# A change to a kernel

A Trainium2 kernel in raw Bass. Each change is traced through the code before it is run; then its result is given, and at the end why.

## The inputs

From the reference program:

~~~python
D_MODEL = 1024
BATCH = 1
SEQ = 512
DEPTH = 1
N_HEADS = 16
HEAD_DIM = D_MODEL // N_HEADS
N_MIXERS = 2
CHUNK = 64
LEFT_CHUNKS = 8
BAND = (LEFT_CHUNKS + 1) * CHUNK
REL_CLIP = 128
N_REL = (CHUNK - 1) + REL_CLIP + 1
Q_BLOCK = 128
D_FF = int(math.ceil(D_MODEL * 8 / 3 / 256) * 256)
N_A_LAYERS = (DEPTH + N_MIXERS - 1) // N_MIXERS
RMS_EPS = 1e-6
N_BRANCH = 4
BRANCH_WIDTH = 512
EPS = 1e-6
GM_GROUPS = 4
GM_CHUNK = 128
GM_GROUP_DIM = BRANCH_WIDTH // GM_GROUPS
DSA_HEADS = 4
DSA_HEAD_DIM = BRANCH_WIDTH // DSA_HEADS
DSA_LATENT = 128
IDX_HEADS = 4
IDX_DIM = 64
TOPK_MAX = 256
CONV_WIDTH = 3
FOX_HEADS = 4
FOX_HEAD_DIM = BRANCH_WIDTH // FOX_HEADS
W = BRANCH_WIDTH
IN_SPLITS = (
    W, W, W,
    W, DSA_LATENT, IDX_HEADS * IDX_DIM, IDX_DIM, IDX_HEADS, W,
    W, W, W, W,
    W, W, W, FOX_HEADS, W,
    N_BRANCH * D_MODEL,
)
IN_WIDTH = sum(IN_SPLITS)
_drawn_inputs = setup_inputs
def setup_inputs(seed=0):
    out = dict(first_inputs(seed))
    for name, value in second_inputs(seed + 1).items():
        if name != "x":
            out[name + "_2"] = value
    return out
def setup_inputs(seed=0):
    import zlib
    import numpy as np
    out = dict(_drawn_inputs(seed))
    spreads = {}
    factors = {'g_post_mix': 3.314,
     'g_pre_ffn': 3.199,
     'g_post_ffn': 4.819,
     'norm_g_2': 4.023,
     'gm_ln_g_2': 28.183,
     'gm_ln_b_2': 64.0,
     'gm_b_s_2': 6.193,
     'dsa_kv_g_2': 22.882,
     'dsa_w_uk_2': 4.159,
     'fox_b_f_2': 50.424}
    for name, (base, spread) in spreads.items():
        noise = np.random.default_rng([zlib.crc32(name.encode()), seed]).standard_normal(out[name].shape)
        drawn = base * np.exp(spread * noise) if base else spread * noise
        out[name] = __import__('jax').numpy.asarray(drawn.astype(out[name].dtype))
    for name, factor in factors.items():
        out[name] = (out[name] * factor).astype(out[name].dtype)
    return out
~~~

## The kernel

This version passes the check below. Parts that the changes do not touch are left out, as marked.

~~~python
from contextlib import ExitStack
import numpy as np
import concourse.bass as bass
from concourse import mybir
F32 = mybir.dt.float32
F32R = mybir.dt.float32r
ACT = mybir.ActivationFunctionType
ALU = mybir.AluOpType
AX_X = mybir.AxisListType.X
P = 128
S = 512
TT = S // P
D = 1024
KD = D // P
# ... lines 15 to 20 left out
GU = (8, 8, 6)
QUADS = 2
QK2 = GU[0] // 2
ST = S // 2
W = 512
KW = W // P
# ... lines 27 to 34 left out
BLK = 2048
RING = 2
PARTS = 4
# ... lines 38 to 44 left out
    _at += _width
IN_W = _at
LAST_AT = 384
ORDER = "adcb"
# ... lines 49 to 58 stand in the diff
def plan():
    first, use, done, n, e, open_blocks = {}, {}, [], 0, 0, 0
    def add(name, blocks, uses):
        nonlocal n, e, open_blocks
        first[name], use[name] = n, e
        for i in range(blocks):
            token = uses == TT and blocks == 2 and name not in FEATURE_MAJOR
            if uses % blocks or (token and i < blocks - 1):
                open_blocks += 1
                done.append(("w_used", open_blocks))
            else:
                done.append(("bank_full", e + uses * (i + 1) // blocks))
        if done[-1][0] == "w_used":
            open_blocks -= 1
            done[-1] = ("bank_full", e + uses)
# ... lines 74 to 94 left out
    add("qi", 1, 2)
    add("a_uz", 4, 8)
    add("d_q", 2, 4)
    add("d_k", 2, 4)
    add("d_v", 2, TT)
    add("d_z", 2, 4)
    add("c", 8, 16)
    add("b_q", 2, 4)
    add("b_z", 2, 4)
    for br in ORDER:
        for half in range(2):
            add(f"gate_{br}{half}", 2, 4)
            add(f"branch_{br}{half}", 1, 4)
    for h in range(2):
        add(f"out{h}", 2, TT)
    return first, use, done
FIRST, USE, DONE = plan()
N_OPERANDS = len(DONE)
# ... lines 113 to 130 stand in the diff
            b += 1
        else:
            loaded(b, ordinary % RING)
            ordinary += 1
            b += 1
    split_at, last = {}, {}
    for b in range(N_OPERANDS):
        split_at[b] = RING if b == FIRST["a_v"][0] else (b - (b > FIRST["a_v"][0])) % RING
# ... lines 139 to 145 stand in the diff
U_FOX = HEADS * TT
U_DSA = U_FOX + BH * TT
N_UNITS = len(UNITS)
# ... lines 149 to 164 left out
def build(nc, dram, out):
    ctx = ExitStack()
    with ctx:
        def sb(name, shape, dt=F32):
            return ctx.enter_context(nc.sbuf_tensor(name, shape, dt))
        def sem(name):
            return ctx.enter_context(nc.semaphore(name))
# ... lines 172 to 179 left out
        with nc.sbuf_tensor("act_f32", [P, 2, 3 * KW, S], F32) as act_f32, nc.sbuf_tensor("arena_r", [P, 13576], F32R) as arena_r:
            pass
        act_hi = sb("act_hi", [P, 3 * KW, S], F32R)
# ... lines 183 to 222 left out
        m_sb = view(0, TT, D)
# ... lines 224 to 228 left out
        w_raw = [w_ring[0][:, :], w_ring[1][:, :], view(9216, BLK), view(9216 + BLK, BLK)]
        even, odd = g_first[:, 0:S], g_first[:, S:2 * S]
        sums = {n: g_post[:, ST * i:ST * i + ST] for i, n in enumerate(("s3", "s1", "s2", "s4"))}
        lhs_raw = {"a11": even[:, 0:ST], "a12": odd[:, 0:ST], "a22": odd[:, ST:S], **sums}
        s4_place = [arena_r[:, 4096 + QK2 * ST * i:4096 + QK2 * ST * (i + 1)].rearrange("p (c s) -> p c s", s=ST) for i in range(2)]
        lhs_hi, lhs_lo = ({n: part[:, 2 * i:2 * i + 2, :].rearrange("p c (x s) -> p (c x) s", s=ST)
                           for i, n in enumerate(("a12", "a22", "s3", "a11", "s1", "s2"))} for part in (act_hi, act_lo))
        lhs_hi["s4"], lhs_lo["s4"] = s4_place
        w_hi, w_lo = ([*ring, part[:, 6:6 + KW, :].rearrange("p c s -> p (c s)")] for ring, part in ((w_hi, act_hi), (w_lo, act_lo)))
        p1_kept, p5_kept = view(6144, 2, S), view(8192, 2, S)
        m11_second, m12_second, m22_second, m21_second = (act_f32[:, i, j:j + 2, :] for i, j in ((0, 10), (0, 6), (0, 8), (1, 6)))
        av = view(0, TT, W)
        a_mix = view(2048, KW, S)
        a_sz = view(4096, 2, S)
        a_y = view(4096 + 2 * S, 2, S)
        qi_st, ki_st, ki_rest = act_hi[:, KW:KW + IDX_H, :], act_hi[:, 2 * KW, :], act_lo[:, 2 * KW, :]
        a_ws = view(6144 + 3 * S, KW, P)
# ... lines 246 to 271 left out
        slot = {br: i % 3 for i, br in enumerate(ORDER)}
# ... lines 273 to 276 left out
        bank = [ctx.enter_context(nc.psum_tensor(f"bank{i}", [P, S], F32)) for i in range(4)]
# ... lines 278 to 284 left out
        w_loaded = [sem(f"w_loaded{i}") for i in range(4)]
        w_half = [sem(f"w_half{i}") for i in range(RING)]
        first_gain = sem("first_gain")
        w_rounded, w_split, w_used = sem("w_rounded"), sem("w_split"), sem("w_used")
        bank_full = sem("bank_full")
        bank_free = [sem(f"bank_free{i}") for i in range(4)]
# ... lines 291 to 304 left out
        sc_ready, sc_free, part_done, s_ready = sem("sc_ready"), sem("sc_free"), sem("part_done"), sem("s_ready")
        max_ready, p_ready, rinv_ready, pn_ready = sem("max_ready"), sem("p_ready"), sem("rinv_ready"), sem("pn_ready")
        tp_ready, pT_ready, pv_done = sem("tp_ready"), sem("pT_ready"), sem("pv_done")
# ... lines 308 to 314 stand in the diff
        c_copied, wi_ready, f_abs, f_exp, f_log, f_ls = (sem(n) for n in ("c_copied", "wi_ready", "f_abs", "f_exp", "f_log", "f_ls"))
        c_ready, prep_ready, prep_free = sem("c_ready"), sem("prep_ready"), sem("prep_free")
        score_added, score_masked, topk_step = sem("score_added"), sem("score_masked"), sem("topk_step")
# ... lines 318 to 326 left out
        def freed(e):
            return bank_free[e % 4], e // 4 + 1
# ... lines 329 to 333 left out
        def quad_drained(f, i):
            where = QUAD_BANK[i]
# ... lines 336 to 350 left out
        stream = dram["weights"]
        out_rows = out.rearrange("(t p) d -> p t d", p=P)
        pre_use = {"pre0": 0, "pre1": 1, "pre2": 2}
        def half_at(name, t, j):
            return FIRST_HALVES.index((t, j)) if name == "pre0" else 2 * (TT * pre_use[name] + t) + j
# ... lines 356 to 366 left out
        @block.sync
        def _(sp):
            def load(b):
# ... lines 370 to 378 stand in the diff
                for o in range(b, end):
                    load(o)
# ... lines 381 to 393 stand in the diff
            sp.dma_start(x_sb[:, 0, :], x_tok[:, 0, :]).then_inc(x_tile[0], 16)
            def first_block(b):
                for h, what in ((0, w_half[b]), (1, w_loaded[b])):
                    part = slice(BLK // 2 * h, BLK // 2 * h + BLK // 2)
                    sp.dma_start(w_ring[b][:, part], stream[b, :, part]).then_inc(what, 16)
# ... lines 399 to 409 left out
            for i in range(HEADS // QK_HEADS):
# ... lines 411 to 417 left out
                load(FIRST[f"qk{i}"] + 3)
# ... lines 419 to 421 left out
            for f in range(QUADS):
                loads(FIRST[f"gu{f}"], FIRST[f"quad{f}"])
                load_quad(f)
            loads(FIRST["gu2"], FIRST["gu2"] + 2)
            sp.wait_ge(lhs_split, len(LHS) * QK2 * QUADS)
# ... lines 427 to 433 stand in the diff
            sp.dma_start(g_post[:, W:2 * W], dram["ln_b"].partition_broadcast(P)).then_inc(gpost_loaded, 16)
            sp.dma_start(a_bs, dram["gm_b"].partition_broadcast(P)).then_inc(aconst_loaded, 16)
            sp.dma_start(a_ws, dram["gm_wT"]).then_inc(aconst_loaded, 16)
# ... lines 437 to 455 left out
            for t in range(TT):
                sp.wait_ge(out_b_ready, t + 1)
                sp.dma_start(out_tok[:, t, out_cut(t):D], m_sb[:, t, out_cut(t):D]).then_inc(out_stored, 16)
            sp.wait_ge(out_stored, 2 * 16 * TT)
        @block.gpsimd
        def _(pool):
# ... lines 462 to 474 left out
                        nc.gpsimd.tensor_tensor(rstd[:, n:n + 1], var[:, n:n + 1], minus_half[:, :], ALU.pow).then_inc(rstd_done, 1)
            reciprocal_roots("pre0")
            for h in range(HEADS):
# ... lines 478 to 483 stand in the diff
            pool.wait_ge(tri_made, 1)
            nc.gpsimd.affine_select(out=tri[:, 0:P], in_=tri[:, 0:P], compare_op=ALU.is_ge, fill=0.0, base=0,
                                    pattern=[[1, P]], channel_multiplier=-1).then_inc(tri_made, 1)
# ... lines 487 to 497 left out
        def _(act):
            def split_parts(b):
                if b >= N_OPERANDS:
                    return
                if b >= RING:
# ... lines 503 to 510 stand in the diff
                        act.wait_ge(folded, 8 * (QUADS + 1))
                for i in range(PARTS):
                    if b < RING and i in (0, PARTS // 2):
                        act.wait_ge(w_loaded[b] if i else w_half[b], 16)
                    cols = part_columns(i)
                    nc.scalar.activation(w_hi[SPLIT_AT[b]][:, cols], w_raw[SLOT[b]][:, cols], ACT.Copy).then_inc(w_rounded, 1)
                    yield
            def split(b):
                step(split_parts(b), PARTS)
            def read_out(dst, e, func=ACT.Copy):
                act.wait_ge(bank_full, e + 1)
                nc.scalar.activation(dst, bank[e % 4][:, :], func).then_inc(bank_free[e % 4], 1)
            def sum_squares(name, t, src, place=None):
# ... lines 524 to 526 left out
                nc.scalar.activation(junk[:, 0:src.shape[-1]] if place is None else place, src, ACT.Square,
# ... lines 528 to 572 left out
            def attention(lo, hi, o_done):
                for i in range(lo, hi + 7):
# ... lines 575 to 598 left out
                    if lo <= i - 3 < hi:
# ... lines 600 to 608 left out
                        else:
                            act.wait_ge(pv_done, u - t - TT + t // 2 * 2 + 2)
                            place = pair_pT[t // 2][:, 0:2 * nk].rearrange("p (j s) -> p j s", s=2 * P)
# ... lines 612 to 651 left out
            def queries_out(i):
                e = USE[f"qk{i}"] + 1
                for c in range(2):
                    act.wait_ge(bank_full, e + 1)
                    nc.scalar.activation(q_st[i % 2][pair[c], c, :], bank[e % 4][pair[c], :], ACT.Copy, scale=HD ** -0.5).then_inc(q_rounded, 1)
                    yield
            def keys_out(i):
                e = USE[f"qk{i}"]
                for c in range(2):
                    act.wait_ge(bank_full, e + 1)
                    nc.scalar.activation(k_st[i % 2][pair[c], c, :], bank[e % 4][pair[c], :], ACT.Copy).then_inc(k_rounded, 1)
# ... lines 663 to 687 left out
            def round_lhs(f, p, *names):
                for name in names:
                    if name in sums:
                        act.wait_ge(x_summed, 4 * (QK2 * f + p) + 1 + ("s3", "s1", "s2", "s4").index(name))
                    nc.scalar.activation(lhs_hi[name][:, p, :], lhs_raw[name], ACT.Copy).then_inc(lhs_rounded, 1)
            def gated_pair(f, p):
# ... lines 694 to 698 left out
                round_lhs(f, p, "a11", "s3")
# ... lines 700 to 702 left out
                round_lhs(f, p, "s1")
                if p == QK2 - 1:
                    split(b + 3)
                    round_lhs(f, p, "s2", "s4", "a12", "a22")
                else:
                    round_lhs(f, p, "s2", "s4", "a12", "a22")
                    split(b + 3)
            def quad_out(f, i, dst):
                for r in range(2):
                    act.wait_ge(quad_full, 2 * quad_at(f, i) + r + 1)
                    nc.scalar.activation(dst[:, r, :], quad_bank[QUAD_BANK[i]][r][:, :], ACT.Copy).then_inc(quad_free[QUAD_BANK[i]][r], 1)
            for f in range(QUADS):
# ... lines 715 to 733 stand in the diff
            for i in range(GU[QUADS]):
                b, e = FIRST[f"gu{QUADS}"] + i, USE[f"gu{QUADS}"] + 2 * i
                if i >= 2:
# ... lines 737 to 740 left out
                if i < GU[QUADS] - 1:
# ... lines 742 to 745 left out
            for t in range(TT):
                act.wait_ge(*freed(USE["down0"] + t))
                sum_squares("post2a", t, m_sb[:, t, 0:W])
# ... lines 749 to 753 left out
            for t in range(TT):
# ... lines 755 to 758 left out
                nc.scalar.activation(av[:, t, :], bank[e % 4][:, :], ACT.Copy, accum_out=mean[:, t:t + 1]).then_inc(bank_free[e % 4], 1)
# ... lines 760 to 779 left out
            for c in range(2):
                e = USE["qi"] + c
                act.wait_ge(bank_full, e + 1)
                for p in range(2):
                    nc.scalar.activation(qi_st[pair[p], 2 * c + p, :], bank[e % 4][pair[p], :], ACT.Copy).then_inc(qi_rounded, 1)
            split(FIRST["qi"] + 2)
            def round_y(br, j, src):
                act.wait_ge(y_ready[br], j + 1)
                nc.scalar.activation(y_hi[slot[br]][:, j, :], src, ACT.Copy).then_inc(y_rounded[br], 1)
# ... lines 789 to 837 left out
            def fox_out(u):
                if u % TT == TT - 1:
                    h = (u - U_FOX) // TT
                    act.wait_ge(o_free, O_FOX + h + 1)
                    nc.scalar.activation(y_hi[slot["d"]][:, h, :], sz[:, h, :], ACT.Copy).then_inc(y_rounded["d"], 1)
# ... lines 843 to 905 left out
            for j in range(KW):
                act.wait_ge(o_free, O_DSA + j + 1)
                nc.scalar.activation(y_hi[slot["b"]][:, j, :], sz[:, j, :], ACT.Copy).then_inc(y_rounded["b"], 1)
# ... lines 909 to 911 left out
            for h in range(2):
                split(FIRST[f"out{h}"] + 2)
                split(FIRST[f"out{h}"] + 3)
                for t in range(TT):
# ... lines 916 to 922 left out
                    if h == 1:
# ... lines 924 to 926 left out
                        part = slice(0, out_cut(t))
# ... lines 928 to 931 left out
        def _(dve):
# ... lines 933 to 941 left out
            def split(b):
                step(split_parts(b), PARTS)
# ... lines 944 to 963 left out
            def scale_first(t, h):
                part = slice(W * h, W * h + W)
# ... lines 966 to 975 left out
            def split_xT(name, t, js=(0, 1)):
                for j in js:
                    q = half_at(name, t, j)
                    dve.wait_ge(xT_rounded, q + 1)
                    part = (slice(None), slice(4 * j, 4 * j + 4), slice(P * t, P * t + P))
                    nc.vector.tensor_tensor(xT_lo[part], xp[q % 4][:, :].rearrange("p (c s) -> p c s", s=P), xT_hi[part].bitcast(F32),
                                            ALU.subtract).then_inc(xT_split, 1)
            def norms(r, src, add_b, gain_b, early, late=None):
                post, pre = f"post{r}", f"pre{r}"
                def update(t):
                    scale_rows(x_sb[:, t, :], src[:, t, :], post, t, x_sb[:, t, :], ALU.add).then_inc(x_updated, 1)
# ... lines 987 to 1052 left out
            def attention(lo, hi, o_done, o_done_early=None):
                for i in range(lo, hi + 7):
# ... lines 1055 to 1057 left out
                    if i < hi:
# ... lines 1059 to 1061 left out
                        if kind == "fox":
                            dve.wait_ge(sc_free, i - U_FOX + 1)
                            dve.wait_ge(cum_loaded, 16)
                            nc.vector.tensor_tensor(s, s, negcumk[:, h, 0:nk], ALU.add).then_inc(part_done, 1)
                            dve.wait_ge(part_done, i - U_FOX + 1)
                            nc.vector.tensor_tensor(s[:, nk - P:nk], s[:, nk - P:nk], cmask[:, :], ALU.add).then_inc(s_ready, 1)
# ... lines 1068 to 1078 left out
                        if kind == "dsa":
                            nc.vector.scalar_tensor_tensor(out=s, in0=sc[i % 2][:, 0:nk], scalar=BD ** -0.5,
                                                           in1=cmask[:, :] if t == 0 else sel[t], op0=ALU.mult,
                                                           op1=ALU.add).then_inc(s_ready, 1)
# ... lines 1083 to 1086 left out
                    if lo <= i - 1 < hi:
# ... lines 1088 to 1092 left out
                        nc.vector.tensor_scalar(s_ring[:, u % 4, 0:nk], s_ring[:, u % 4, 0:nk], rinv[:, u % 4:u % 4 + 1], None,
                                                ALU.mult).then_inc(pn_ready, 1)
# ... lines 1095 to 1119 left out
            def pair_out(u):
                if u % (2 * TT) == 2 * TT - 1:
                    hp = u // (2 * TT)
                    dve.wait_ge(o_rounded, hp + 1)
                    nc.vector.tensor_tensor(oT_lo[:, hp, :], ob[:, :], oT_hi[:, hp, :].bitcast(F32), ALU.subtract).then_inc(o_free, 1)
            def queries_split(i):
                e, q = USE[f"qk{i}"] + 1, q_st[i % 2]
                for c in range(2):
                    dve.wait_ge(q_rounded, 2 * i + c + 1)
                    nc.vector.scalar_tensor_tensor(out=q[pair[1 - c], c, :], in0=bank[e % 4][pair[c], :], scalar=HD ** -0.5,
                                                   in1=q[pair[c], c, :].bitcast(F32), op0=ALU.mult, op1=ALU.subtract)\
                        .then_inc(bank_free[e % 4] if c else first_split, 1)
                    yield
            def keys_split(i):
                e, k = USE[f"qk{i}"], k_st[i % 2]
                for c in range(2):
                    dve.wait_ge(k_rounded, 2 * i + c + 1)
                    nc.vector.tensor_tensor(k_lo[i % 2][c][pair[c], :], bank[e % 4][pair[c], :], k[pair[c], c, :].bitcast(F32), ALU.subtract)\
                        .then_inc(bank_free[e % 4] if c else k_split, 1)
# ... lines 1139 to 1151 left out
            def gain_wo(h, t):
# ... lines 1153 to 1155 left out
                part = slice(W * h, W * h + W)
                nc.vector.tensor_tensor(m_sb[:, t, part], bank[e % 4][:, :], g_post[:, part], ALU.mult).then_inc(bank_free[e % 4], 1)
# ... lines 1158 to 1161 left out
            step(parts, PARTS)
# ... lines 1163 to 1166 left out
            norms(1, m_sb, lambda t: None, lambda t: gain_wo(1, t), FIRST["wo1"] + 2, FIRST["wo1"] + 3)
            def add_down(h, t):
                e = USE[f"down{h}"] + t
# ... lines 1170 to 1176 stand in the diff
                part = slice(W * h, W * h + W)
                nc.vector.tensor_tensor(m_gained[:, t, part], m_sb[:, t, part], g_post[:, part], ALU.mult).then_inc(gained, 1)
                dve.wait_ge(gained, TT * h + t + 1)
            def split_lhs(f, p, *names):
                for name in names:
                    dve.wait_ge(lhs_rounded, lhs_at(f, p, name))
                    nc.vector.tensor_tensor(lhs_lo[name][:, p, :], lhs_raw[name], lhs_hi[name][:, p, :].bitcast(F32), ALU.subtract).then_inc(lhs_split, 1)
            def gated(e, place, silu):
                dve.wait_ge(*freed(e))
                dve.wait_ge(bank_full, e + 2)
                nc.vector.tensor_tensor(place, silu, bank[(e + 1) % 4][:, :], ALU.mult).then_inc(bank_free[(e + 1) % 4], 1)
                dve.wait_ge(*freed(e + 1))
            def gated_pair(f, p, folds):
                b, e = FIRST[f"gu{f}"] + 2 * p, USE[f"gu{f}"] + 4 * p
                n = 4 * (QK2 * f + p)
                step(folds, 1)
                gated(e, even, sg[:, 0, :])
                nc.vector.tensor_tensor(sums["s3"], even[:, 0:ST], even[:, ST:S], ALU.subtract).then_inc(x_summed, 1)
# ... lines 1195 to 1235 stand in the diff
                if count > 2:
                    dve.wait_ge(folded, count - 2)
                nc.vector.tensor_tensor(dst, dst, src, ALU.add).then_inc(folded, 1)
            def folds_of(f):
                n = 8 * f
                for r in range(2):
                    m12, m21, m22 = m_sb[:, r, W:2 * W], m_sb[:, 2 + r, 0:W], m_sb[:, 2 + r, W:2 * W]
                    fold(m22, p5_kept[:, r, :], n + 1, (f, SUM_1, r), (f, SUM_3, r))
                    fold(m21, p1_kept[:, r, :], n + 2, (f, WHOLE, r), (f, SUM_4, r))
                    yield
                    fold(m12, p1_kept[:, r, :], n + 3, (f, PLAIN_22, r))
# ... lines 1247 to 1249 left out
            def second_folds():
                n = 8 * QUADS
                for dst, src, which in ((m_sb[:, 0:2, 0:W], m11_second, PLAIN_21), (m_sb[:, 0:2, W:2 * W], m12_second, PLAIN_22),
                                        (m_sb[:, 2:4, 0:W], m21_second, SUM_4), (m_sb[:, 2:4, W:2 * W], m22_second, SUM_3)):
                    for r in range(2):
                        n += 1
                        fold(dst[:, r, :], src[:, r, :], n, (1, which, r))
                    yield
            def add_p3(f):
                place = m12_second if f else m_sb[:, 0:2, W:2 * W]
                for r in range(2):
                    dve.wait_ge(quad_free[QUAD_BANK[SUM_2]][r], quad_drained(f, SUM_2))
                    dve.wait_ge(quad_full, 2 * quad_at(f, PLAIN_22) + r + 1)
                    nc.vector.tensor_tensor(place[:, r, :], place[:, r, :], quad_bank[2][r][:, :], ALU.add).then_inc(quad_free[2][r], 1)
            folds = iter(())
            for f in range(QUADS):
# ... lines 1266 to 1279 stand in the diff
            step(folds, 1)
            step(folds, 2)
            step(folds, 1)
            seconds = second_folds()
            for i in range(GU[QUADS]):
                gated(USE[f"gu{QUADS}"] + 2 * i, a_sb[:, i % 2, :], sg[:, i % 2, :])
                dve.wait_ge(act_rounded, i + 1)
                nc.vector.tensor_tensor(act_lo[:, i, :], a_sb[:, i % 2, :], act_hi[:, i, :].bitcast(F32), ALU.subtract).then_inc(act_split, 1)
                if i < GU[QUADS] - 1:
                    split(FIRST[f"gu{QUADS}"] + i + 2)
# ... lines 1290 to 1301 left out
            for t in range(TT):
# ... lines 1303 to 1305 left out
                nc.vector.tensor_scalar(mean[:, t:t + 1], mean[:, t:t + 1], 1.0 / W, None, ALU.mult).then_inc(mean_ready, 1)
                dve.wait_ge(mean_ready, t + 1)
                nc.vector.tensor_scalar(av[:, t, :], av[:, t, :], mean[:, t:t + 1], None, ALU.subtract).then_inc(av_centred, 1)
# ... lines 1309 to 1312 left out
            for t in range(TT):
                e = USE["cwf"] + t
                dve.wait_ge(c_copied, t + 1)
                nc.vector.tensor_scalar(wi[:, t, :], bank[e % 4][:, P + IDX_D:P + IDX_D + IDX_H], IDX_H ** -0.5, None, ALU.mult).then_inc(wi_ready, 1)
                nc.vector.tensor_tensor(fb[:, t, :], bank[e % 4][:, P + IDX_D + IDX_H:P + IDX_D + IDX_H + BH], bf[:, :], ALU.add)\
                    .then_inc(bank_free[e % 4], 1)
# ... lines 1319 to 1321 left out
            nc.vector.scalar_tensor_tensor(out=fna[:, :, :], in0=fb[:, :, :], scalar=-1.0, in1=fb[:, :, :], op0=ALU.mult, op1=ALU.min).then_inc(f_abs, 1)
# ... lines 1323 to 1328 left out
            for t in range(TT):
                scale_rows(av[:, t, :], av[:, t, :], "ln", t, g_post[:, 0:W]).then_inc(ln_scaled, 1)
                dve.wait_ge(ln_scaled, t + 1)
                nc.vector.tensor_tensor(av[:, t, :], av[:, t, :], g_post[:, W:2 * W], ALU.add).then_inc(ln_done, 1)
            dve.wait_ge(f_log, 1)
            nc.vector.scalar_tensor_tensor(out=ls[:, :, :], in0=fb[:, :, :], scalar=0.0, in1=fl[:, :, :], op0=ALU.min, op1=ALU.subtract).then_inc(f_ls, 1)
            for c in range(2):
# ... lines 1336 to 1340 left out
                last.then_inc(bank_free[e % 4], 1)
            dve.wait_ge(aconst_loaded, 32)
            for g in range(KW):
                n = PREP_MIX + g
                dve.wait_ge(prep_ready, n + 1)
                nc.vector.tensor_tensor(a_mix[:, g, :].rearrange("p (c t) -> p c t", t=P), sc[n % 2][:, :].rearrange("p (c t) -> p c t", t=P),
                                        a_bs[:, g:g + 1, :].broadcast_to([P, TT, P]), ALU.add).then_inc(prep_free, 1)
            split(FIRST["qi"] + 2)
            dve.wait_ge(ki_rounded, 1)
            nc.vector.tensor_tensor(ki_rest, sc[PREP_KI % 2][:, :], ki_st.bitcast(F32), ALU.subtract).then_inc(prep_free, 1)
            def small_products():
                dve.wait_ge(wi_ready, TT)
                for t in range(1, TT):
                    for h in range(IDX_H):
# ... lines 1355 to 1357 left out
                        if h == 0:
                            ins = nc.vector.tensor_scalar(sel[t], r, wi[:, t, h:h + 1], None, ALU.mult)
                        else:
                            dve.wait_ge(score_added, j)
                            ins = nc.vector.scalar_tensor_tensor(out=sel[t], in0=r, scalar=wi[:, t, h:h + 1], in1=sel[t], op0=ALU.mult, op1=ALU.add)
                        ins.then_inc(score_added, 1)
                        yield
            def split_y(br, j, src):
                dve.wait_ge(y_rounded[br], j + 1)
                nc.vector.tensor_tensor(y_lo[slot[br]][:, j, :], src, y_hi[slot[br]][:, j, :].bitcast(F32), ALU.subtract).then_inc(y_split[br], 1)
            small = small_products()
            for j in range(KW):
# ... lines 1370 to 1373 left out
                nc.vector.tensor_tensor(a_mix[:, j, :], a_mix[:, j, :], bank[e % 4][:, :], ALU.mult).then_inc(bank_free[e % 4], 1)
# ... lines 1375 to 1378 left out
                nc.vector.tensor_tensor(a_y[:, j % 2, :], a_mix[:, j, :], a_sz[:, j % 2, :], ALU.mult).then_inc(y_ready["a"], 1)
                split_y("a", j, a_y[:, j % 2, :])
                split(FIRST["a_uz"] + j + 2)
            def selection():
                n = 0
                for t in range(1, TT):
                    dve.wait_ge(score_masked, t)
                    for r in range(TOPK // 8):
# ... lines 1387 to 1392 left out
                        if r == TOPK // 8 - 1:
                            nc.vector.tensor_scalar(sel[t], sel[t], TAKEN, NEG, ALU.not_equal, ALU.mult).then_inc(topk_step, 1)
# ... lines 1395 to 1401 left out
            def fox_out(u):
                if u % TT == TT - 1:
# ... lines 1404 to 1408 left out
                    nc.vector.tensor_tensor(sz[:, h, :], ob[:, :], sz[:, h, :], ALU.mult).then_inc(o_free, 1)
# ... lines 1410 to 1415 left out
            def convolution():
                def gate(j):
# ... lines 1418 to 1420 left out
                    nc.vector.tensor_tensor(c_acc, c_acc, bank[(e + 2) % 4][:, :], ALU.mult).then_inc(bank_free[(e + 2) % 4], 1)
# ... lines 1422 to 1424 left out
                    nc.vector.tensor_tensor(c_acc, c_acc, c_sz, ALU.mult).then_inc(y_ready["c"], 1)
# ... lines 1426 to 1429 left out
                for j in range(KW):
# ... lines 1431 to 1437 left out
                    nc.vector.tensor_tensor(c_y[:, 2:2 + S], c_y[:, 2:2 + S], bank[(e + 1) % 4][:, :], ALU.mult).then_inc(bank_free[(e + 1) % 4], 1)
# ... lines 1439 to 1442 left out
                    nc.vector.tensor_scalar(c_acc, c_y[:, 0:S], convw[:, j, 0:1], None, ALU.mult).then_inc(conv_step, 1)
                    yield
                    for i in (1, 2):
                        dve.wait_ge(conv_step, 3 * j + i)
                        nc.vector.scalar_tensor_tensor(out=c_acc, in0=c_y[:, i:i + S], scalar=convw[:, j, i:i + 1], in1=c_acc, op0=ALU.mult,
                                                       op1=ALU.add).then_inc(conv_step, 1)
# ... lines 1449 to 1461 left out
            def dsa_out(u):
                if u % TT == TT - 1:
# ... lines 1464 to 1468 left out
                    nc.vector.tensor_tensor(sz[:, h, :], ob[:, :], sz[:, h, :], ALU.mult).then_inc(o_free, 1)
# ... lines 1470 to 1500 left out
            def add_out(h, t):
                e = USE[f"out{h}"] + t
                dve.wait_ge(bank_full, e + 1)
                place = x_sb[:, t, W * h:W * h + W]
# ... lines 1505 to 1510 left out
            def scale_out(t, products):
# ... lines 1512 to 1514 left out
                part = slice(out_cut(t), D)
# ... lines 1516 to 1547 left out
        def _(pe):
# ... lines 1549 to 1573 left out
            def token_major(first, e, counts, wid, lhs_hi, lhs_lo, before=None, after=None, order=None, rest_last={}):
                blocks = first if isinstance(first, tuple) else tuple(range(first, first + len(counts)))
                total = sum(counts)
                for i, t, *some in order or [(i, t) for i in range(len(counts)) for t in range(TT)]:
# ... lines 1578 to 1583 left out
                    for k in ks:
                        if t == 0:
                            pe.wait_ge(w_split, PARTS * b + (k + 1 if kc <= PARTS else PARTS))
                        at = BLK // max(kc, KD // 2) * k
# ... lines 1588 to 1601 left out
                    if (i, t) in rest_last:
                        rest_last[i, t]()
                        for k in ks:
                            at = BLK // max(kc, KD // 2) * k
# ... lines 1606 to 1676 left out
            def attention(lo, hi, operands, group, begin, finish, joined=None):
                for i in range(lo, hi + 7):
# ... lines 1679 to 1705 left out
                    if not joined and lo <= i - 5 < hi and UNITS[i - 5][2] % 2:
# ... lines 1707 to 1712 left out
                        for j in range(t + 1):
                            first = max(j, t - 1)
                            at = P * (2 * j + first - t + 1)
# ... lines 1716 to 1738 left out
            def mha_values(g, key_tiles):
# ... lines 1740 to 1744 left out
                for j in key_tiles:
                    for c in range(QK_HEADS):
                        h = QK_HEADS * g + c
                        at = head_pT_at[h % 3] + S * j
# ... lines 1749 to 1751 left out
            for i in range(HEADS // QK_HEADS):
                at = (((), ()), (MHA_FIRST_AT, MHA_AT), (MHA_AT, MHA_AT))[min(i, 2)]
# ... lines 1754 to 1769 left out
            for half in range(2):
                tok = slice(S // 2 * half, S // 2 * half + S // 2)
                for i in range(2):
# ... lines 1773 to 1778 left out
                    for c in range(2):
                        if half == 0:
                            open_bank(e + c)
                        at = ((), (((3,), (0,))[c]))[i] if half == 0 else ()
                        feature_chunk(b, e + c, c, KD, xT_hi, xT_lo, tok, full=half == 1, steps=last_tiles, at=at,
                                      arriving=half == 0 and c == 0)
            def quad(f):
                b = FIRST[f"quad{f}"]
                last_uses = USE[f"gu{f + 1}"] - 4
                for i, name in enumerate(LHS):
                    o, where = b + i, QUAD_BANK[i]
# ... lines 1790 to 1926 left out
            for part in range(2):
                e = USE["out1"] + TT - 1 + part
                open_bank(e)
                for k in range(KD):
                    b, at = FIRST["out1"] + k // KW, W * (k % KW) + W // 2 * part
# ... lines 1932 to 1935 left out
def pack_rows(w, rows, cols):
    part = w[rows][:, cols].reshape(-1, P, len(cols)).transpose(1, 0, 2)
# ... lines 1938 to 1941 left out
def weight_stream(a):
# ... lines 1943 to 1956 left out
    w_down, at = a["w_down"][0], 0
# ... lines 1958 to 1989 left out
    for br in ORDER:
        n = BRANCH[br]
        for half in range(2):
            for i in range(2):
                at = col["gates"][0] + D * n + W * half + 256 * i
# ... lines 1995 to 2000 left out
def kernel(**inputs):
# ... lines 2002 to 2022 left out
    for name, v in arrays.items():
        v = np.ascontiguousarray(v)
        feeds[f"in_{name}"] = v
        dram[name] = nc.dram_tensor(f"in_{name}", v.shape, mybir.dt.from_np(v.dtype), kind="ExternalInput").ap()
# ... lines 2027 to 2030 left out
~~~

## The check

Each version is built for the chip and then run in the instruction-level simulator with its race detector on. The run must end, and the outputs must be finite and agree with the reference within bounds. A version can fail by a data race, a semaphore race, a deadlock, NaN or inf, wrong values, a read of memory that it has not written, or a refusal by the build. The simulator fills memory that was never written with NaN and refuses most reads of bytes that still belong to an earlier tile.

## Change 1, to the kernel above

~~~diff
--- before.py
+++ after.py
@@ -49,10 +49,10 @@
 BRANCH = {"a": 0, "b": 1, "c": 2, "d": 3}
 FEATURE_MAJOR = {"b_q", "d_q", "d_k", "d_z", "b_z"} | {f"gate_{br}{i}" for br in ORDER for i in range(2)}
 QK_HEADS = P // HD
-WHOLE, SUM_1, SUM_2, PLAIN_22, SUM_3, PLAIN_21, SUM_4 = range(7)
-LHS = ("a11", "s1", "s2", "s4", "s3", "a12", "a22")
+WHOLE, SUM_1, PLAIN_21, SUM_2, PLAIN_22, SUM_3, SUM_4 = range(7)
+LHS = ("a11", "s1", "a12", "s2", "s4", "s3", "a22")
 LHS_STEP = {"a11": 0, "s3": 1, "s1": 2, "s2": 3, "s4": 4, "a12": 5, "a22": 6}
-QUAD_BANK = (0, 2, 1, 2, 1, 0, 1)
+QUAD_BANK = (0, 2, 0, 1, 2, 1, 1)
 MHA_AT, MHA_FIRST_AT, PAIR_AT, ONE_AT = (1, 3, 5, 7), (3, 5, 7), (0, 4), (0,)
 TAIL_AT = (0, 2, 3, 5, 6, 8, 10, 11, 13, 14), (0, 2, 4, 5, 7, 8)
 SMALL_AT = (((1, 3, 4, 6, 7), (0, 3, 5, 7)), ((0, 3, 6), (0, 4)), ((0, 4), (0, 4)), ((), ()))
@@ -113,18 +113,20 @@
 def places():
     slot, loads, at, ordinary, count = {}, {}, {}, 0, [0] * 4
     quads = {FIRST[f"quad{f}"]: f for f in range(QUADS)}
-    def loaded(b, where):
-        slot[b], at[b] = where, len(at)
+    def loaded(b, where, place=None):
+        slot[b] = where
+        at[b] = len(set(at.values())) if place is None else place
         count[where] += 1
         loads[b] = count[where]
     b = 0
     while b < N_OPERANDS:
         if b in quads:
-            loaded(b + WHOLE, 2)
+            loaded(b + WHOLE, 0)
             loaded((b, "12"), 3)
             loaded(b + PLAIN_22, 0)
             loaded(b + PLAIN_21, 1)
-            slot[b + SUM_1], slot[b + SUM_2], slot[b + SUM_3], slot[b + SUM_4] = 2, 2, 3, 1
+            loaded((b, "11"), 2, at[b + WHOLE])
+            slot[b + SUM_1], slot[b + SUM_2], slot[b + SUM_3], slot[b + SUM_4] = 2, 2, 3, 2
             b += len(LHS)
         elif b == FIRST["a_v"][0]:
             loaded(b, 2)
@@ -139,7 +141,7 @@
         last[b] = max((o for o in range(b) if split_at[o] == split_at[b]), default=None)
     return slot, loads, at, split_at, last
 SLOT, LOADS, STREAM_AT, SPLIT_AT, BEFORE = places()
-N_BLOCKS = len(STREAM_AT)
+N_BLOCKS = len(set(STREAM_AT.values()))
 UNITS = [("mha", h, t) for h in range(HEADS) for t in range(TT)]
 UNITS += [("fox", h, t) for h in range(BH) for t in range(TT)]
 UNITS += [("dsa", h, t) for h in range(BH) for t in range(TT)]
@@ -308,7 +310,7 @@
         o_free, o_rounded = sem("o_free"), sem("o_rounded")
         olat_ready, ydsa_ready = sem("olat_ready"), sem("ydsa_ready")
         act_rounded, act_split = sem("act_rounded"), sem("act_split")
-        w_summed, x_summed = sem("w_summed"), sem("x_summed")
+        w_chained, w_paired, x_summed = sem("w_chained"), sem("w_paired"), sem("x_summed")
         lhs_rounded, lhs_split = sem("lhs_rounded"), sem("lhs_split")
         quad_full, folded = sem("quad_full"), sem("folded")
         quad_free = [[sem(f"quad_free{i}{r}") for r in range(2)] for i in range(3)]
@@ -370,9 +372,6 @@
                 where = SLOT[b]
                 if b >= RING:
                     before = max(o for o in range(b) if SLOT[o] == where)
-                    for f in range(QUADS):
-                        if before == FIRST[f"quad{f}"] + PLAIN_22:
-                            sp.wait_ge(w_summed, 4 * f + 3)
                     sp.wait_ge(w_split, PARTS * (before + 1))
                 sp.dma_start(w_raw[where], stream[STREAM_AT[b], :, :]).then_inc(w_loaded[where], 16)
             def loads(b, end):
@@ -381,13 +380,12 @@
             def load_quad(f):
                 b = FIRST[f"quad{f}"]
                 if f:
-                    sp.wait_ge(w_summed, 4 * f)
-                sp.dma_start(w_raw[2], stream[STREAM_AT[b + WHOLE], :, :]).then_inc(w_loaded[2], 16)
-                if f:
-                    sp.wait_ge(w_split, PARTS * (FIRST[f"quad{f - 1}"] + SUM_3 + 1))
+                    sp.wait_ge(w_split, PARTS * (FIRST[f"quad{f - 1}"] + SUM_4 + 1))
+                sp.dma_start(w_raw[2], stream[STREAM_AT[b, "11"], :, :]).then_inc(w_loaded[2], 16)
                 sp.dma_start(w_raw[3], stream[STREAM_AT[b, "12"], :, :]).then_inc(w_loaded[3], 16)
+                load(b + WHOLE)
+                load(b + PLAIN_21)
                 load(b + PLAIN_22)
-                load(b + PLAIN_21)
             x_tok = dram["x"].rearrange("(t p) d -> p t d", p=P)
             x2_tok = x2_dram.rearrange("(t p) d -> p t d", p=P)
             out_tok = out_rows
@@ -427,7 +425,6 @@
             sp.dma_start(g_post[:, :], dram["g_post_ffn"].partition_broadcast(P)).then_inc(gpost_loaded, 16)
             sp.dma_start(g_first[:, :], dram["norm_g"].partition_broadcast(P)).then_inc(gains_loaded, 16)
             loads(FIRST["gu2"] + 2, FIRST["a_v"][0])
-            sp.wait_ge(w_summed, 4 * QUADS)
             loads(FIRST["a_v"][0], FIRST["a_uz"])
             sp.wait_ge(x_updated, 2 * TT)
             sp.dma_start(g_post[:, 0:W], dram["ln_g"].partition_broadcast(P)).then_inc(gpost_loaded, 16)
@@ -478,6 +475,21 @@
                 pool.wait_ge(bias_loaded[h % 4], 16 * (h // 4 + 1))
                 nc.gpsimd.memset(biases[h % 4][0:CHUNK, BIAS_W - CHUNK:BIAS_W], NEG).then_inc(bias_ready, 1)
             reciprocal_roots("post1", "pre1")
+            def add_weights(where, b, which, done):
+                nc.gpsimd.dma_start(w_raw[where], stream[STREAM_AT[b, "12"] if which is None else STREAM_AT[b + which], :, :],
+                                    accum_op=ALU.add).then_inc(done, 16)
+            for f in range(QUADS):
+                b = FIRST[f"quad{f}"]
+                pool.wait_ge(w_loaded[2], 16 * (f + 1))
+                add_weights(2, b, None, w_chained)
+                pool.wait_ge(w_loaded[3], 16 * (f + 1))
+                add_weights(3, b, PLAIN_22, w_paired)
+                pool.wait_ge(w_chained, 16 * (3 * f + 1))
+                pool.wait_ge(w_split, PARTS * (b + SUM_1 + 1))
+                add_weights(2, b, PLAIN_22, w_chained)
+                pool.wait_ge(w_chained, 16 * (3 * f + 2))
+                pool.wait_ge(w_split, PARTS * (b + SUM_2 + 1))
+                add_weights(2, b, PLAIN_21, w_chained)
             reciprocal_roots("post2", "pre2")
             pool.wait_ge(x_updated, 2 * TT)
             nc.gpsimd.memset(tri, 1.0).then_inc(tri_made, 1)
@@ -503,8 +515,10 @@
                     if b in LOADS:
                         act.wait_ge(w_loaded[SLOT[b]], 16 * LOADS[b])
                     for f in range(QUADS):
-                        if b - FIRST[f"quad{f}"] in (SUM_1, SUM_2, SUM_3, SUM_4):
-                            act.wait_ge(w_summed, 4 * f + 1 + (SUM_1, SUM_2, SUM_3, SUM_4).index(b - FIRST[f"quad{f}"]))
+                        if b - FIRST[f"quad{f}"] in (SUM_1, SUM_2, SUM_4):
+                            act.wait_ge(w_chained, 16 * (3 * f + 1 + (SUM_1, SUM_2, SUM_4).index(b - FIRST[f"quad{f}"])))
+                        if b - FIRST[f"quad{f}"] == SUM_3:
+                            act.wait_ge(w_paired, 16 * (f + 1))
                     if BEFORE[b] is not None:
                         block_done(act, BEFORE[b])
                     else:
@@ -715,19 +729,19 @@
                 for p in range(QK2):
                     gated_pair(f, p)
                 b = FIRST[f"quad{f}"]
-                split(b + SUM_2)
+                split(b + PLAIN_21)
                 if f:
                     act.wait_ge(folded, 8)
                 quad_out(f, WHOLE, p1_kept)
+                split(b + SUM_2)
+                quad_out(f, SUM_1, p5_kept)
                 split(b + PLAIN_22)
-                quad_out(f, SUM_1, p5_kept)
+                quad_out(f, PLAIN_21, m11_second if f else m_sb[:, 0:2, 0:W])
                 split(b + SUM_3)
                 quad_out(f, SUM_2, m12_second if f else m_sb[:, 0:2, W:2 * W])
-                split(b + PLAIN_21)
                 split(b + SUM_4)
                 quad_out(f, SUM_3, m22_second if f else m_sb[:, 2:4, W:2 * W])
                 split(b + len(LHS))
-                quad_out(f, PLAIN_21, m11_second if f else m_sb[:, 0:2, 0:W])
                 split(b + len(LHS) + 1)
                 quad_out(f, SUM_4, m21_second if f else m_sb[:, 2:4, 0:W])
             act.wait_ge(quad_full, 2 * quad_at(QUADS, 0))
@@ -1170,7 +1184,8 @@
                 dve.wait_ge(folded, 8 + 16)
                 dve.wait_ge(bank_full, e + 1)
                 part = m_sb[:, t, W * h:W * h + W]
-                nc.vector.tensor_tensor(part, part, bank[e % 4][:, :], ALU.add).then_inc(bank_free[e % 4], 1)
+                nc.vector.tensor_tensor(part, *((bank[e % 4][:, :], part) if h else (part, bank[e % 4][:, :])), ALU.subtract if h else ALU.add)\
+                    .then_inc(bank_free[e % 4], 1)
             def gain_down(h, t):
                 dve.wait_ge(gpost_loaded, 32)
                 dve.wait_ge(*freed(USE[f"down{h}"] + t))
@@ -1195,41 +1210,22 @@
                 split_lhs(f, p, "a11")
                 split_lhs(f, p, "s3")
                 split(b + 2)
-                if p == QK2 - 1:
-                    quad_sum(f, SUM_1)
                 step(folds, 1)
                 gated(e + 2, odd, sg[:, 1, :])
-                nc.vector.tensor_tensor(sums["s1"], even[:, ST:S], odd[:, ST:S], ALU.add).then_inc(x_summed, 1)
+                nc.vector.tensor_tensor(sums["s1"], odd[:, ST:S], even[:, ST:S], ALU.subtract).then_inc(x_summed, 1)
                 dve.wait_ge(x_summed, n + 2)
-                nc.vector.tensor_tensor(sums["s2"], sums["s1"], even[:, 0:ST], ALU.subtract).then_inc(x_summed, 1)
+                nc.vector.scalar_tensor_tensor(out=sums["s2"], in0=sums["s1"], scalar=-1.0, in1=even[:, 0:ST], op0=ALU.mult,
+                                               op1=ALU.subtract).then_inc(x_summed, 1)
                 dve.wait_ge(x_summed, n + 3)
-                nc.vector.tensor_tensor(sums["s4"], odd[:, 0:ST], sums["s2"], ALU.subtract).then_inc(x_summed, 1)
+                nc.vector.scalar_tensor_tensor(out=sums["s4"], in0=odd[:, 0:ST], scalar=-1.0, in1=sums["s2"], op0=ALU.mult,
+                                               op1=ALU.subtract).then_inc(x_summed, 1)
                 split_lhs(f, p, "s1")
                 if p == QK2 - 1:
                     split(b + 3)
                     split_lhs(f, p, "s2", "s4", "a12", "a22")
-                    quad_sum(f, SUM_2)
                 else:
                     split_lhs(f, p, "s2", "s4", "a12", "a22")
                     split(b + 3)
-            def quad_sum(f, which):
-                n = 4 * f + (SUM_1, SUM_2, SUM_3, SUM_4).index(which)
-                b = FIRST[f"quad{f}"]
-                if which == SUM_1:
-                    dve.wait_ge(w_loaded[3], 16 * LOADS[b, "12"])
-                    dve.wait_ge(w_split, PARTS * (b + WHOLE + 1))
-                    ins = nc.vector.tensor_tensor(w_raw[2], w_raw[3], w_raw[2], ALU.subtract)
-                if which == SUM_2:
-                    dve.wait_ge(w_loaded[0], 16 * LOADS[b + PLAIN_22])
-                    dve.wait_ge(w_split, PARTS * (b + SUM_1 + 1))
-                    ins = nc.vector.tensor_tensor(w_raw[2], w_raw[0], w_raw[2], ALU.subtract)
-                if which == SUM_3:
-                    ins = nc.vector.tensor_tensor(w_raw[3], w_raw[0], w_raw[3], ALU.subtract)
-                if which == SUM_4:
-                    dve.wait_ge(w_split, PARTS * (b + PLAIN_21 + 1))
-                    ins = nc.vector.tensor_tensor(w_raw[1], w_raw[1], w_raw[2], ALU.subtract)
-                ins.then_inc(w_summed, 1)
-                dve.wait_ge(w_summed, n + 1)
             def fold(dst, src, count, *drained):
                 for f, i, r in drained:
                     dve.wait_ge(quad_free[QUAD_BANK[i]][r], quad_drained(f, i))
@@ -1266,14 +1262,12 @@
                 for p in range(QK2):
                     gated_pair(f, p, folds)
                 b = FIRST[f"quad{f}"]
+                split(b + PLAIN_21)
                 split(b + SUM_2)
-                quad_sum(f, SUM_3)
                 split(b + PLAIN_22)
                 split(b + SUM_3)
-                split(b + PLAIN_21)
-                quad_sum(f, SUM_4)
+                add_p3(f)
                 split(b + SUM_4)
-                add_p3(f)
                 split(b + len(LHS))
                 split(b + len(LHS) + 1)
                 folds = folds_of(f)
~~~

### Trace

1. The hunks in order.
- Names and `LHS`: quad products reordered to a11, s1, a12, s2, s4, s3, a22; `QUAD_BANK` permuted.
- `places()`: WHOLE goes to raw slot 0, a second copy "11" of its stream block goes to slot 2, SUM_4 moves to slot 2.
- Semaphores: `w_summed` is replaced by `w_chained` and `w_paired`.
- SP loads: `w_summed` waits removed, `load_quad` reordered.
- Pool: four accumulating DMAs per quad into `w_raw[2]` and `w_raw[3]`.
- ACT `split_parts`: new waits. ACT quad loop: P21 is drained third.
- DVE: `add_down` subtracts for h=1, s1/s2/s4 change sign, `quad_sum` is removed, the splits are reordered and `add_p3` moves.

2. Do the signs agree? Old right-hand sums were 12−11, 22−T1, 22−12 and 21−T2. New ones are 11+12, 11+12+22, 12+22 and 11+12+22+21. Replace b12 and b21 by −B12 and −B21, and a12 and a22 by −A12 and −A22; the second output column is then negated.
- s1·T1 becomes (A22−A21)(B11+B12), matching `odd − even`.
- s2 becomes A21−A22−A11 = −s1−A11, as written.
- s4 becomes −A12−s2, as written, and s3 is unchanged.
- a22 times the old `21 − T2` becomes A22 times the full sum.
- m12 and m22 come out negated; `add_down` for h=1 computes bank − part.
The algebra closes, with one PSUM operand per instruction.

3. Does `STREAM_AT` still match the unchanged packing? The first places in order are WHOLE, "12", PLAIN_22, PLAIN_21, as before. "11" takes WHOLE's place explicitly, and `len(set(at.values()))` does not count it again. `N_BLOCKS` uses the set too. Closed.

4. The chain on slot 2, f=0. SP loads "11", giving `w_loaded[2]`=16; Pool adds "12", giving `w_chained`=16; ACT waits 16 for SUM_1. Pool waits 16 and `PARTS * (b + SUM_1 + 1)`, then adds 22 (32); it waits 32 and SUM_2's split, then adds 21 (48). ACT waits 32 and 48 for SUM_2 and SUM_4. For f=1, SP reloads slots 2 and 3 only after quad 0's SUM_4 split, and the add waits `w_loaded[2]` at 32. One DMA at a time raises `w_chained`, so no partial counts from two DMAs mix. `w_paired` rises once per f. The Trainium skill's DMA page says accumulation needs the GpSimd path and that an accumulating DMA must wait for the semaphore of an earlier DMA on the same bytes; both hold.

5. Slots 0 and 1. `load(b + PLAIN_22)` finds before = b+WHOLE and waits for its split. Following gu blocks wait for PLAIN_22 or PLAIN_21. The adds read DRAM, so no raw slot is read by them. a_v's slot 2 load finds SUM_4 of quad 1 as predecessor, which covers the removed `w_summed` wait. Closed.

6. Split order. The last pair issues indices 0 and 1; then both engines issue 2, 3, 4, 5, 6, 7, 8. Is there a cycle? P21 needs bank 0, drained by `quad_out(f, WHOLE, p1_kept)`, which precedes split SUM_2. P22 needs bank 2, drained by `quad_out(f, SUM_1, ...)` before split P22. SUM_3 needs bank 1, drained by SUM_2's output before split SUM_4. `add_p3`, ahead of DVE's SUM_4 split, needs SUM_2 drained and P22 full; both depend only on splits 3 and 4, already issued. No cycle in the printed lines.

7. Destinations of the early drain, f=0: P21 goes to `m_sb[:, 0:2, 0:W]`, a destination unchanged for quad 0. For f=1 it goes to `m11_second`. Which bytes are these? `m11_second` is `act_f32[:, 0, 10:12, :]`. `act_f32` is allocated as `[P, 2, 3 * KW, S]`, closed at once with `pass`, and `act_hi = sb("act_hi", [P, 3 * KW, S], F32R)` is allocated next, so plane 0 of `act_f32` occupies the place of `act_hi`. The allocation of `act_lo` is left out, but plane 0 is the one that matters.

8. Who else uses `act_hi[:, 10:12, :]`? The `lhs_hi` comprehension enumerates ("a12", "a22", "s3", "a11", "s1", "s2") with `part[:, 2 * i:2 * i + 2, :]`; s2 has i=5, so `lhs_hi["s2"]` is `act_hi[:, 10:12, :]`. So `m11_second` lies on s2. The other overlays: `m12_second` (6:8) on a11, `m22_second` (8:10) on s1, `m21_second` on a11's low part.

9. Is s2 dead when P21 is drained in quad 1? In the old order s2 was product 2 and a12 product 5, so P21's completion followed s2's last matmul. In the new `LHS`, a12 is product 2 and s2 product 3. PE therefore reads `lhs_hi["s2"]` after P21 completes.

10. Does any ACT wait hold the write back? The sequence is `split(b + SUM_2)`, `quad_out(f, SUM_1, p5_kept)`, `split(b + PLAIN_22)`, `quad_out(f, PLAIN_21, m11_second if f else ...)`.
- `split(b + PLAIN_22)` waits for its raw load and for `block_done(act, BEFORE[b])`. With the ring of two, the predecessor of index 4 is index 2, which is P21.
- `quad_out` waits for `quad_full >= 2 * quad_at(f, i) + r + 1` with i = PLAIN_21, again P21's own count.
- The first wait for SUM_2's product comes later: `split(b + SUM_3)`, whose predecessor is index 3, then `quad_out(f, SUM_2, ...)`.
So the ACT write is ordered after product 2 and not after product 3.

11. Could PE be ordered the other way, with s2's matmuls waiting for the drain? That would only make them read overwritten data. PE's quad body is partly left out, but nothing on PE can delay ACT's write except a semaphore ACT waits on, and by step 10 the first wait for SUM_2's product comes later. With split SUM_2 issued earlier, product 3 runs just as ACT writes rows r=0 and r=1 of `m11_second` over s2's high part.

12. The remaining overlays. SUM_2's drain to `m12_second` (on a11) follows product 0; SUM_3's to `m22_second` (on s1) follows product 1; SUM_4's is last. Only P21 moved ahead of its overlaid operand.

13. Weighing. Signs, stream places, the DMA chain and split order close. The certain fault is in quad 1: ACT's drain of P21 writes `act_hi[:, 10:12, :]` while PE's SUM_2 product still has to read s2 there, with no wait between. The values would also be damaged, but the unordered pair is met first. The forecast is a data race in SBUF.

Verdict before the run: it fails with a data race (chance of passing: 4 in 100).

### Result

The version failed with a data race.

~~~text
RaceCondition: Single-core race (core 0)
WRITE(act_f32) without proper synchronization with prior op READ(act_hi) which is PE instruction #2312, but this WRITE is only synchronized with PE instructions through #2310.
Prior Instruction I-8822 :  PE Matmult out=[dt.float32@bank2_set:[[512, 128], [1, 512]]] in=[dt.float32r@w_lo0_set:[[2048, 128], [1, 512]], dt.float32r@act_hi_set+5120:[[6144, 128], [1, 128]]] start_tensor_calc=False stop_tensor_calc=False tile_size=(128, 128) tile_position=(0, 0) 
Current Instruction I-1510 : ACT Activation wait:S[quad_full]>=19 out=[dt.float32@act_f32_set+5120:[[12288, 128], [1, 512]]] in=[dt.float32@bank0_set:[[512, 128], [1, 512]], 0, 1, 0] func=ActivationFunctionType.Copy  update:S[quad_free00]++1
~~~

## Trying a fix

Steps 8 to 10 found this fault. The write at `act_f32` +5120, waiting `quad_full>=19`, is row 0 of quad 1's PLAIN_21 drain. PE #2312 reads `lhs_hi["s2"]` at `act_hi` +5120 for SUM_2. A repair must give that drain a place already dead, as s1's is.

~~~diff
--- before.py
+++ after.py
@@ -239,5 +239,5 @@
         w_hi, w_lo = ([*ring, part[:, 6:6 + KW, :].rearrange("p c s -> p (c s)")] for ring, part in ((w_hi, act_hi), (w_lo, act_lo)))
         p1_kept, p5_kept = view(6144, 2, S), view(8192, 2, S)
-        m11_second, m12_second, m22_second, m21_second = (act_f32[:, i, j:j + 2, :] for i, j in ((0, 10), (0, 6), (0, 8), (1, 6)))
+        m11_second, m12_second, m22_second, m21_second = (act_f32[:, i, j:j + 2, :] for i, j in ((0, 8), (0, 6), (0, 10), (1, 6)))
         av = view(0, TT, W)
         a_mix = view(2048, KW, S)
~~~

PLAIN_21 is product 2 and now lands on s1, last read in product 1. SUM_3 is product 5 and now lands on s2, last read in product 3. Each `quad_full` wait covers those reads, and the folds use the same names. The places stay within rows 6 to 11, clear of the six rows that `gu2` fills, and no wait or count changes. A later fault in values or in a left-out reader remains possible, but the printed order supports a pass. Chance of passing: 87 in 100.

The patched version passed the check.

The pass confirms that the race on `m11_second` is gone and that the chain, signs and split order hold beside the new places. The patch cures the fault: it exchanges two storage places, adds no wait and gives up no part of the change. The sentence before the patch that a repair must give the drain a dead place is too strict: an ACT wait for SUM_2's product before the drain would also order the write after the reads of s2. That was not run. That the s1 and s2 places are free when drained rests partly on PE's left-out quad body. The patched version was not run on a chip.

## Why change 1 failed

The rule that decides the case, from the message, is that a write must be synchronized with the earlier read; a wait for one product does not cover the reads of the next. Before the change s2 was product 2 and a12 product 5, so P21's own `quad_full` covered the s2 reads.

A chip would be exposed too: the Trainium skill's architecture page calls unsynchronized access by independent engines a real hazard. Whether wrong values would appear there was not tested.

The trace in hindsight. The forecast was right. Steps 8 to 10 decided it.

Step 5 is false where it says "no raw slot is read by them": the Trainium skill's DMA page says an accumulate reads its destination, so the adds read and rewrite `w_raw[2]` and `w_raw[3]`. The step's conclusion about slots 0 and 1 stands.

Step 6 is false where it says that what `add_p3` needs depends only on splits 3 and 4: ACT issues `quad_out(f, SUM_2, ...)` after `split(b + SUM_3)`, so SUM_2's drain also waits behind split 5. DVE has issued its own split 5 before `add_p3`, so the conclusion of no cycle stands.

Step 7's overlay was inferred from the allocation order; the message confirms it. Step 8's `act_lo` remark and step 10's `block_done` rested on left-out lines.

The patched version, with the same chain, signs and split order, bears out the conclusions of steps 2 to 6.

To carry over. When products are reordered and their drains overwrite operand storage, list for each drain the operand it lands on and check that the operand's last product is no later than the product the drain waits for.
